# Four-layer transformer trunk with three attention mixers and gated feed-forward blocks

A Trainium2 kernel in Tile, and a series of changes to it. Each change is traced through the code, then its result is given.

The kernel carries 256 tokens of width 1024 through four layers, each a mixer chosen by `MIXER[L]` followed by a gated feed-forward block with a short convolution, all in unrolled Python loops. Weights arrive by DMA two units of 1024 columns at a time, and `split` turns an f32 operand into an F32R `hi` and `lo` so that `mm3` forms a product from three matmuls. TensorE accumulates into PSUM tiles of the tags "mm", "big", "tr" and "ot", which together fill the eight banks; a "big" tile spans two of them. ScalarE does copies, squares and exponentials, while VectorE does the row minima, the scaling and the residual adds. The recorded reads and writes of each tile order the engines, and a tag's next tile waits until a slot's earlier tile has been read.

## The inputs

The reference program's inputs, by name, type and shape:

~~~text
x: float32 [1, 256, 1024]
rel_table: float32 [32, 16]
norm_gains: float32 [4, 4, 1024]
a_w_in: float32 [2, 1024, 9216]
a_w_o: float32 [2, 1024, 1024]
b_w_in: float32 [1, 1024, 1280]
b_sinks: float32 [1, 16]
b_w_o: float32 [1, 1024, 1024]
c_w_in: float32 [1, 1024, 1840]
c_cmp_pos: float32 [1, 2, 32, 64]
c_cmp_w1: float32 [1, 2, 2048, 256]
c_cmp_w2: float32 [1, 2, 256, 64]
c_w_o: float32 [1, 1024, 1024]
ffn_w_up: float32 [4, 1024, 5632]
ffn_conv_w: float32 [4, 3, 5632]
ffn_conv_b: float32 [4, 5632]
ffn_w_down: float32 [4, 2816, 1024]
~~~

## The kernel

This version passes the check below.

~~~python
import math
from contextlib import ExitStack
import numpy as np
import concourse.bass as bass
import concourse.tile as tile
from concourse import mybir
from concourse.masks import make_identity
F32 = mybir.dt.float32
F32R = mybir.dt.float32r
BF16 = mybir.dt.bfloat16
AF = mybir.ActivationFunctionType
ALU = mybir.AluOpType
AX = mybir.AxisListType
PSUM = bass.MemoryType.PSUM
DRAM = bass.MemoryType.DRAM
P = 128
D = 1024
KB = D // P
S = 256
H = 16
HD = 64
NPAIR = H // 2
DEPTH = 4
N_MIXERS = 3
D_FF = 2816
NFF = D_FF // P
NUM_BUCKETS = 32
MAX_DISTANCE = 2048
EPS = 1e-6
BIG = 1e30
DILATIONS = ((128, 1), (512, 4), (2048, 16))
NVAR = 5
RB = 384
SCALE = 0.125
UNIT = 1024
U = 2
AHEAD = 8
FREE = 4
MIXER = [i % N_MIXERS for i in range(DEPTH)]
def unit_cols(w, cols):
    return w[:, cols].reshape(KB, P, -1).transpose(1, 0, 2).reshape(P, -1)
def tok_units(w):
    blocks = w.reshape(KB, P, 512).transpose(1, 0, 2)
    return [blocks[:, 2 * i : 2 * i + 2].reshape(P, -1) for i in range(4)]
def a_units(w_in, w_o):
    HQ = H * HD
    out = []
    def qk(hp):
        for g in range(3):
            for i in range(2):
                c0 = (g * 3 + i) * HQ + hp * P
                out.append(unit_cols(w_in, slice(c0, c0 + P)))
    def v(hp):
        for g in range(3):
            c0 = (g * 3 + 2) * HQ + hp * P
            both = w_in[:, c0 : c0 + 2 * P].reshape(KB, P, 2 * P).transpose(1, 0, 2)
            for half in range(2):
                out.append(both[:, 4 * half : 4 * half + 4].reshape(P, -1))
    for hp in range(0, NPAIR, 2):
        if hp + 2 < NPAIR:
            v(hp)
        qk(hp)
        qk(hp + 1)
    v(NPAIR - 2)
    out += [w_o[k * P : (k + 1) * P] for k in range(KB)]
    return out
def pair_cols(r):
    return np.concatenate([np.arange(r * HD, (r + 1) * HD), np.arange((8 + r) * HD, (9 + r) * HD)])
def b_units(w_in, w_o):
    HQ = H * HD
    out = tok_units(w_in[:, np.concatenate([pair_cols(r) for r in range(4)])])
    out += [unit_cols(w_in, slice(HQ + i * P, HQ + (i + 1) * P)) for i in range(2)]
    out += [unit_cols(w_in, pair_cols(r)) for r in range(4, NPAIR)]
    out += [w_o[pair_cols(r)] for r in range(NPAIR)]
    return out
def c_units(w_in, w1, w_o):
    HQ = H * HD
    kv = [slice(HQ + i * P, HQ + (i + 1) * P) for i in range(6)]
    out = tok_units(w_in[:, np.concatenate([pair_cols(r) for r in range(4)])])
    out += [unit_cols(w_in, kv[0]), unit_cols(w_in, kv[1])]
    for i in range(2):
        blocks = w1[i].reshape(16, P, 256)
        for c in range(4):
            out.append(blocks[4 * c : 4 * c + 4].transpose(1, 0, 2).reshape(P, -1))
    out += [unit_cols(w_in, kv[2]), unit_cols(w_in, kv[4])]
    both = np.concatenate([w_in[:, kv[3]], w_in[:, kv[5]]], 1).reshape(KB, P, 2 * P).transpose(1, 0, 2)
    for half in range(2):
        out.append(both[:, 4 * half : 4 * half + 4].reshape(P, -1))
    gate = np.zeros((D, P), w_in.dtype)
    gate[:, : 3 * H] = w_in[:, HQ + 6 * P :]
    out.append(unit_cols(gate, slice(0, P)))
    out += [unit_cols(w_in, pair_cols(r)) for r in range(4, NPAIR)]
    out += [w_o[pair_cols(r)] for r in range(NPAIR)]
    return out
def ff_units(w_up, w_down):
    out = tok_units(np.concatenate([w_up[:, c : c + P] for c in (0, D_FF, P, D_FF + P)], 1))
    for i in range(2, NFF):
        out.append(unit_cols(w_up, slice(i * P, (i + 1) * P)))
        out.append(unit_cols(w_up, slice(D_FF + i * P, D_FF + (i + 1) * P)))
    out += [w_down[k * P : (k + 1) * P] for k in range(NFF)]
    return out
def pack_weights(t, layers):
    units = []
    for i in layers:
        j = i // N_MIXERS
        if MIXER[i] == 0:
            units += a_units(t["a_w_in"][j], t["a_w_o"][j])
        elif MIXER[i] == 1:
            units += b_units(t["b_w_in"][j], t["b_w_o"][j])
        else:
            units += c_units(t["c_w_in"][j], t["c_cmp_w1"][j], t["c_w_o"][j])
        units += ff_units(t["ffn_w_up"][i], t["ffn_w_down"][i])
    if len(units) % U:
        units.append(np.zeros_like(units[0]))
    n = len(units) // U
    packed = np.empty((n, P, U, UNIT), np.float32)
    for k, u in enumerate(units):
        packed[k // U, :, k % U] = u
    return packed.reshape(n, P, U * UNIT)
def pack_conv(conv_w, conv_b):
    both = np.concatenate([conv_w, conv_b[:, None]], 1)
    return both.reshape(DEPTH, 4, 2, NFF, P).transpose(0, 4, 3, 2, 1).reshape(DEPTH, P, NFF * 8)
def t5_bucket(d):
    max_exact = NUM_BUCKETS // 2
    df = np.maximum(d, 1).astype(np.float32)
    large = max_exact + (
        np.log(df / np.float32(max_exact)) / np.float32(math.log(MAX_DISTANCE / max_exact)) * np.float32(NUM_BUCKETS - max_exact)
    ).astype(np.int32)
    large = np.minimum(large, NUM_BUCKETS - 1)
    return np.where(d < max_exact, d, large)
def shape_constants():
    onehot = np.zeros((64, NVAR, RB), np.float32)
    d = np.arange(RB) - 127
    bucket = t5_bucket(np.maximum(d, 0))
    for v in range(NVAR):
        if v < 3:
            window, dil = DILATIONS[v]
            ok = (d >= 0) & (d % dil == 0) & (d <= window)
        elif v == 3:
            ok = (d >= 0) & (d <= 127)
        else:
            ok = d >= 0
        for i in range(RB):
            if ok[i]:
                onehot[bucket[i], v, i] = 1.0 / SCALE
            else:
                onehot[NUM_BUCKETS, v, i] = -BIG / SCALE
    pos = np.arange(S).reshape(2, P).T
    valid = (16 * np.arange(16) + 31)[None, None] <= pos[:, :, None]
    mask_c = np.where(valid, 0.0, BIG).astype(np.float32)
    mask_c = np.broadcast_to(mask_c[:, :, None], (P, 2, 8, 16)).reshape(P, 256)
    any_c = np.broadcast_to((pos >= 31).astype(np.float32)[:, :, None], (P, 2, 8)).reshape(P, 16)
    slot = (np.arange(P)[:, None] // 16 == np.arange(8)[None]).astype(np.float32)
    return onehot.reshape(64, NVAR * RB), np.concatenate([mask_c, any_c, slot], 1).copy()
class Trunk:
    def __init__(self, ctx, tc, ins, out, layers):
        self.tc, self.nc, self.ctx, self.ins, self.out, self.layers = tc, tc.nc, ctx, ins, out, layers
        nc = self.nc
        def pool(name, bufs=1, space=None):
            kw = {} if space is None else {"space": space}
            return ctx.enter_context(tc.tile_pool(name=name, bufs=bufs, **kw))
        self.const = pool("const")
        self.work = pool("work")
        self.small = pool("small", 8)
        self.wpool = pool("weights")
        self.dram = pool("scratch", 1, DRAM)
        self.psum = pool("psum", 1, PSUM)
        self.unit = 0
        self.behind = None
        self.pool_every = 0
        self.n_ps = 0
    def ps_mm(self, name):
        return self.psum.tile([P, 512], F32, tag="mm", bufs=2, name=name)
    def ps_big(self, name):
        return self.psum.tile([P, 2, 512], F32, tag="big", bufs=1, name=name)
    def ps_tr(self, name):
        return self.psum.tile([P, 512], F32, tag="tr", bufs=2, name=name)
    def ps_ot(self, name):
        return self.psum.tile([P, 512], F32, tag="ot", bufs=2, name=name)
    def ps_y(self, t, name):
        if t == 0:
            y = self.ps_big(f"y0_{name}")
            return [y[:, i] for i in range(2)]
        return [self.ps_ot(f"y1_{i}_{name}") for i in range(2)]
    def split(self, hi, lo, src, engine=None):
        self.nc.scalar.activation(hi, src, AF.Copy)
        (engine or self.nc.vector).tensor_tensor(lo, src, hi.bitcast(F32), op=ALU.subtract)
    def next_unit(self):
        nc = self.nc
        u = self.unit
        self.unit += 1
        c, j = divmod(u, U)
        if j == 0:
            self.raw = self.wpool.tile([P, U * UNIT], F32, tag="raw", bufs=2, name=f"raw{c}")
            nc.sync.dma_start(self.raw, self.ins["weights"][c])
        hi = self.wpool.tile([P, UNIT], F32R, tag="wh", bufs=8, name=f"wh{u}")
        lo = self.wpool.tile([P, UNIT], F32R, tag="wl", bufs=8, name=f"wl{u}")
        with ExitStack() as ctx:
            if self.behind is not None and u >= self.behind[0]:
                for ins in self.behind[1]:
                    ctx.enter_context(self.tc.issue_after(ins))
                if u >= self.behind[0] + AHEAD:
                    self.behind = None
            pool = self.pool_every and u % self.pool_every == 0
            self.split(hi, lo, self.raw[:, j * UNIT : (j + 1) * UNIT], nc.gpsimd if pool else None)
        return hi, lo
    def mm3(self, out, lhs, rhs, start, stop):
        lh, ll = lhs
        rh, rl = rhs
        mm = self.nc.tensor.matmul
        mm(out, lh, rh, start=start, stop=False)
        mm(out, lh, rl, start=False, stop=False)
        mm(out, ll, rh, start=False, stop=stop)
    def setup(self):
        nc, ins = self.nc, self.ins
        self.h = [self.const.tile([P, D], F32, name=f"h{t}") for t in range(2)]
        for t in range(2):
            nc.sync.dma_start(self.h[t], ins["x"][t * P : (t + 1) * P])
        self.ident = self.const.tile([P, P], F32, name="ident")
        make_identity(nc, self.ident)
        self.neg_half = self.const.tile([P, 1], F32, name="neg_half")
        nc.gpsimd.memset(self.neg_half, -0.5)
        self.cst = self.const.tile([P, 280], F32, name="cst")
        nc.sync.dma_start(self.cst, ins["masks"])
    def bias_setup(self):
        nc, ins = self.nc, self.ins
        self.rows = self.dram.tile([H, NVAR * RB], F32, name="rows")
        with self.tc.tile_pool(name="setup", bufs=1) as sp:
            onehot = sp.tile([64, NVAR * RB], F32, name="onehot")
            nc.sync.dma_start(onehot, ins["onehot"])
            table = sp.tile([64, 32], F32, name="table")
            nc.gpsimd.memset(table, 1.0)
            nc.sync.dma_start(table[:NUM_BUCKETS, :H], ins["rel_table"])
            rows = sp.tile([H, NVAR * RB], F32, name="rows_sb")
            for i in range(4):
                n = NVAR * RB // 4
                ps = self.ps_mm(f"rows_ps{i}")
                nc.tensor.matmul(ps[:32, :n], table, onehot[:, i * n : (i + 1) * n], start=True, stop=True)
                nc.vector.tensor_copy(rows[:, i * n : (i + 1) * n], ps[:H, :n])
            nc.sync.dma_start(self.rows, rows)
    def toeplitz(self, dst, head, var, nvar):
        base = self.rows[0:1, 0:1]
        src = bass.AP(base.tensor, base.offset + head * NVAR * RB + var * RB, [[1, P], [RB, nvar], [1, S]])
        self.nc.sync.dma_start(dst, src)
    def rstd(self, ms, name):
        nc = self.nc
        v = self.small.tile([P, 1], F32, tag="v", name=f"v_{name}")
        nc.vector.tensor_scalar(v, ms[:, 0:1], ms[:, 1:2], EPS, op0=ALU.add, op1=ALU.add)
        r = self.small.tile([P, 1], F32, tag="r", name=f"r_{name}")
        nc.gpsimd.tensor_tensor(r, v, self.neg_half, op=ALU.pow)
        return r
    def gain(self, layer, n):
        g = self.work.tile([P, D], F32, tag="gain", bufs=2, name=f"gain{layer}_{n}")
        row = self.ins["norm_gains"][layer, n : n + 1]
        self.nc.sync.dma_start(g, bass.AP(row.tensor, row.offset, [[0, P], [1, D]]))
        return g
    def mean_square(self, halves, name):
        ms = self.small.tile([P, 2], F32, tag="ms", name=f"ms_{name}")
        for i, x in enumerate(halves):
            junk = self.work.tile([P, 512], BF16, tag="junk", bufs=1, name=f"junk_{name}_{i}")
            last = self.nc.scalar.activation(junk, x, AF.Square, scale=D**-0.5, accum_out=ms[:, i : i + 1])
        return ms, last
    def post_norm(self, t, y, g, name):
        nc = self.nc
        ms, _ = self.mean_square(y, name)
        z = self.work.tile([P, 2, 512], F32, tag="z", bufs=2, name=f"z_{name}")
        for i in range(2):
            nc.vector.tensor_tensor(z[:, i], y[i], g[:, i * 512 : (i + 1) * 512], op=ALU.mult)
        r = self.rstd(ms, name)
        for i in range(2):
            h = self.h[t][:, i * 512 : (i + 1) * 512]
            nc.vector.scalar_tensor_tensor(h, in0=z[:, i], scalar=r, in1=h, op0=ALU.mult, op1=ALU.add)
    def pre_norm(self, t, g, name):
        nc = self.nc
        h = [self.h[t][:, i * 512 : (i + 1) * 512] for i in range(2)]
        ms, sq = self.mean_square(h, name)
        z = self.work.tile([P, D], F32, tag="z", bufs=2, name=f"z_{name}")
        zh = [z[:, i * 512 : (i + 1) * 512] for i in range(2)]
        for i in range(2):
            nc.vector.tensor_tensor(zh[i], h[i], g[:, i * 512 : (i + 1) * 512], op=ALU.mult)
        r = self.rstd(ms, name)
        for i in range(2):
            last = nc.vector.tensor_scalar(zh[i], zh[i], r, None, op0=ALU.mult)
        if t == 1:
            self.behind = (self.unit + FREE, [sq.ins, last.ins])
        return z
    def transpose_in(self, t, z, yT, name):
        nc = self.nc
        for half in range(2):
            ps = self.ps_tr(f"zT_{name}_{half}")
            for j in range(4):
                k = 4 * half + j
                nc.tensor.transpose(ps[:, j * P : (j + 1) * P], z[:, k * P : (k + 1) * P], self.ident)
            src = ps.rearrange("p (k q) -> p k q", k=4)
            dst = [y[:, 4 * half : 4 * half + 4, t * P : (t + 1) * P] for y in yT]
            nc.scalar.activation(dst[0], src, AF.Copy)
            nc.vector.tensor_tensor(dst[1], src, dst[0].bitcast(F32), op=ALU.subtract)
    def new_yT(self, name):
        return [self.work.tile([P, KB, S], F32R, tag=f"yT{i}", bufs=1, name=f"yT{i}_{name}") for i in range(2)]
    def proj(self, out, yT, unit):
        hi, lo = (u.rearrange("p (k n) -> p k n", k=KB) for u in unit)
        for k in range(KB):
            self.mm3(out, (hi[:, k], lo[:, k]), (yT[0][:, k], yT[1][:, k]), k == 0, k == KB - 1)
    def proj_tok(self, t, out, yT, units, nk=4):
        for u, unit in enumerate(units):
            hi, lo = (w.rearrange("p (k n) -> p k n", k=nk) for w in unit)
            for k in range(nk):
                kb = u * nk + k
                x = [y[:, kb, t * P : (t + 1) * P] for y in yT]
                self.mm3(out, x, (hi[:, k], lo[:, k]), kb == 0, kb == len(units) * nk - 1)
    def early(self, yT, outs, late):
        nc = self.nc
        units = [self.next_unit() for _ in range(4)]
        both = self.ps_big(f"early{self.unit}")
        for t in range(2):
            if t == 1:
                late()
            ps = both[:, t]
            for u, unit in enumerate(units):
                hi, lo = (w.rearrange("p (k n) -> p k n", k=2) for w in unit)
                for k in range(2):
                    kb = 2 * u + k
                    x = [y[:, kb, t * P : (t + 1) * P] for y in yT]
                    self.mm3(ps, x, (hi[:, k], lo[:, k]), kb == 0, kb == KB - 1)
            tok = self.work.tile([P, 512], F32, tag="z", bufs=2, name=f"tok{self.unit}_{t}")
            nc.scalar.activation(tok, ps, AF.Copy)
            for n in range(4):
                nc.tensor.transpose(outs[n][:, t * P : (t + 1) * P], tok[:, n * P : (n + 1) * P], self.ident)
    def rows_mm(self, y, xT, k, unit, start, stop):
        for half in range(2):
            sl = slice(half * 512, half * 512 + 512)
            self.mm3(y[half], xT, (unit[0][:, sl], unit[1][:, sl]), start, stop)
    def qk(self, out, q, k):
        self.mm3(out, q, k, True, True)
    @staticmethod
    def backwards(x):
        ap = [list(a) for a in x.ap]
        return bass.AP(x.tensor, x.offset + ap[-1][1] - 1, ap[:-1] + [[-1, ap[-1][1]]])
    def stats(self, n, name):
        return [self.small.tile([P, n], F32, tag=f"{w}{n}", bufs=6, name=f"{w}_{name}") for w in ("nm", "den")]
    def exps(self, p, s, bias, st, c, floor=BIG):
        nc = self.nc
        nm, den = (x[:, c : c + 1] for x in st)
        nc.vector.tensor_tensor_reduce(p, s, self.backwards(bias), -SCALE, floor, ALU.add, ALU.min, nm)
        nc.scalar.activation(p, p, AF.Exp, bias=nm, scale=-1.0, accum_out=den)
    def scale(self, p, rden, c, more=None):
        if more is None:
            self.nc.vector.tensor_scalar(p, p, rden[:, c : c + 1], None, op0=ALU.mult)
        else:
            self.nc.vector.tensor_scalar(p, p, rden[:, c : c + 1], more, op0=ALU.mult, op1=ALU.mult)
    def p_transposed(self, p0, p1, name):
        nc = self.nc
        ps = self.ps_tr(f"pT_{name}")
        nc.tensor.transpose(ps[:, 0:P], p1[:, P : 2 * P], self.ident)
        nc.tensor.transpose(ps[:, P : 2 * P], p0, self.ident)
        nc.tensor.transpose(ps[:, 2 * P : 3 * P], p1[:, 0:P], self.ident)
        pt = self.pts[self.n_pt % len(self.pts)]
        self.n_pt += 1
        self.split(pt[0][:, P:], pt[1][:, P:], ps[:, : 3 * P])
        return pt
    def pv(self, out, v, pt, start, stop):
        mm = self.nc.tensor.matmul
        for kt in range(2):
            sl = slice(0, S) if kt else slice(S, 2 * S)
            for i in range(2):
                mm(out, v[kt], pt[i][:, sl], start=start and kt == 0 and i == 0, stop=stop and kt == 1 and i == 1)
    def fold(self, o, a, ps, name):
        nc = self.nc
        me, other = slice(64 * a, 64 * a + 64), slice(64 - 64 * a, 128 - 64 * a)
        tmp = self.att.tile([P, S], F32, tag="tmp", bufs=2, name=f"tmp_{name}")
        nc.scalar.activation(tmp[me], ps[other, :S], AF.Copy)
        nc.vector.tensor_tensor(o[me], ps[me, :S], tmp[me], op=ALU.add)
    def att_begin(self):
        self.att_ctx = ExitStack()
        self.att = self.att_ctx.enter_context(self.tc.tile_pool(name="att", bufs=1))
        self.oT = [self.att.tile([P, NPAIR, S], F32R, name=f"oT{i}") for i in range(2)]
        self.pts = [[self.att.tile([P, 2 * S], F32R, name=f"pt{n}_{i}") for i in range(2)] for n in range(2)]
        for pt in self.pts:
            for x in pt:
                self.nc.gpsimd.memset(x[:, :P].bitcast(F32), 0.0)
        self.n_pt = 0
    def p_tiles(self, ng, name):
        p0 = self.att.tile([P, ng, P], F32, tag="p0", bufs=4, name=f"p0_{name}")
        p1 = self.att.tile([P, ng, S], F32, tag="p1", bufs=4, name=f"p1_{name}")
        return p0, p1
    def o_done(self, hp, o):
        self.split(self.oT[0][:, hp], self.oT[1][:, hp], o)
    def out_proj(self, g, name):
        units = [self.next_unit() for _ in range(NPAIR)]
        y = [None, None]
        def part(t, k):
            if y[t] is None:
                y[t] = self.ps_y(t, name)
            x = [o[:, k, t * P : (t + 1) * P] for o in self.oT]
            self.rows_mm(y[t], x, k, units[k], k == 0, k == NPAIR - 1)
        return part, y
    def mixer_a(self, yT, L, finish, late):
        nc = self.nc
        self.att_begin()
        att = self.att
        qkt, vt = {}, {}
        def proj_qk(hp):
            for g in range(3):
                ps = self.ps_mm(f"qk{L}_{hp}_{g}")
                for i in range(2):
                    self.proj(ps[:, i * S : (i + 1) * S], yT, self.next_unit())
                hi = att.tile([P, 2, S], F32R, tag="qkh", bufs=4, name=f"qkh{L}_{hp}_{g}")
                lo = att.tile([P, 2, S], F32R, tag="qkl", bufs=4, name=f"qkl{L}_{hp}_{g}")
                self.split(hi.rearrange("p a b -> p (a b)"), lo.rearrange("p a b -> p (a b)"), ps)
                qkt[hp, g] = (hi, lo)
        def proj_v(hp, late=None):
            units = [[self.next_unit() for _ in range(2)] for g in range(3)]
            tiles = [(self.ps_mm, self.ps_mm, (lambda n: self.ps_big(n)[:, 0]) if late else self.ps_mm)[g](f"v{L}_{hp}_{g}") for g in range(3)]
            if late:
                for t in range(2):
                    if t == 1:
                        late()
                    for g in range(3):
                        self.proj_tok(t, tiles[g][:, t * S : (t + 1) * S], yT, units[g])
            for g in range(3):
                if not late:
                    for t in range(2):
                        self.proj_tok(t, tiles[g][:, t * S : (t + 1) * S], yT, units[g])
                v = att.tile([P, 8, P], F32R, tag="v", bufs=4, name=f"vt{L}_{hp}_{g}")
                self.split(v[:, :, :HD], v[:, :, HD:], tiles[g].rearrange("p (a b) -> p a b", b=HD))
                vt[hp, g] = vt[hp + 1, g] = v
        probs = {}
        def attend_s(hp):
            for a in range(2):
                name = f"{L}_{hp}_{a}"
                bias = self.work.tile([P, 3, S], F32, tag="bias", bufs=2, name=f"bias{name}")
                self.toeplitz(bias, 2 * hp + a, 0, 3)
                rows = slice(64 * a, 64 * a + 64)
                pp = self.p_tiles(3, name)
                st = self.stats(2, name)
                for t in range(2):
                    s = self.ps_big(f"s{name}_{t}").rearrange("p a (c b) -> p (a c) b", c=2)
                    for g in range(3):
                        q = [x[rows, 0, t * P : (t + 1) * P] for x in qkt[hp, g]]
                        k = [x[rows, 1] for x in qkt[hp, g]]
                        self.qk(s[:, g], q, k)
                    n = (t + 1) * P
                    self.exps(pp[t], s[:, :3, :n], bias[:, :, :n], st, t)
                nc.vector.reciprocal(st[1], st[1])
                for t in range(2):
                    self.scale(pp[t], st[1], t)
                probs[hp, a] = pp
        def attend_pv(hp):
            o = att.tile([P, S], F32, tag="o", bufs=1, name=f"o{L}_{hp}")
            for a in range(2):
                name = f"{L}_{hp}_{a}"
                pp = probs.pop((hp, a))
                ps = self.ps_ot(f"ot{name}")
                for g in range(3):
                    pt = self.p_transposed(pp[0][:, g], pp[1][:, g], f"{name}_{g}")
                    c = 2 * (hp % 2) + a
                    v = [vt[hp, g][:, kt * 4 + c] for kt in range(2)]
                    self.pv(ps[:, :S], v, pt, g == 0, g == 2)
                self.fold(o, a, ps, name)
            self.o_done(hp, o)
        proj_v(0, late)
        proj_qk(0)
        for hp in range(NPAIR - 2):
            attend_s(hp)
            attend_pv(hp)
            if hp % 2 == 1 and hp + 1 < NPAIR - 2:
                proj_v(hp + 1)
            proj_qk(hp + 1)
        attend_s(NPAIR - 2)
        proj_qk(NPAIR - 1)
        attend_s(NPAIR - 1)
        proj_v(NPAIR - 2)
        part, y = self.out_proj(None, f"o{L}")
        attend_pv(NPAIR - 2)
        attend_pv(NPAIR - 1)
        for k in range(NPAIR):
            part(0, k)
        finish(0, y)
        for k in range(NPAIR):
            part(1, k)
        finish(1, y)
        self.att_ctx.close()
    def proj_pair(self, yT, r, q):
        ps = self.ps_mm(f"q{self.unit}")
        for i in range(2):
            self.proj(ps[:, i * S : (i + 1) * S], yT, self.next_unit())
        self.q_done(q, r, ps)
    def q_done(self, q, r, ps):
        self.split(*(x[:, r : r + 2].rearrange("p a b -> p (a b)") for x in q), ps)
    def ps_s(self, big, name):
        if big:
            s = self.ps_big(f"s{name}")
            return [s[:, i] for i in range(2)]
        return [self.ps_mm(f"s{name}_{i}") for i in range(2)]
    def early_q(self, yT, q, late):
        tiles = [self.ps_mm(f"q{self.unit}_{r}") for r in range(2)]
        self.early(yT, [x[:, i * S : (i + 1) * S] for x in tiles for i in range(2)], late)
        for r in range(2):
            self.q_done(q, 2 * r, tiles[r])
    def pairs(self, yT, q, attend_s, attend_pv, L, finish):
        part, y, done = None, None, 0
        for r in range(NPAIR):
            attend_s(r)
            if r in (1, 3):
                self.proj_pair(yT, r + 3, q)
            if r == 4:
                part, y = self.out_proj(None, f"o{L}")
            if r >= 1:
                attend_pv(r - 1)
            while part and done < r - 1:
                part(0, done)
                done += 1
        attend_pv(NPAIR - 1)
        for k in range(done, NPAIR):
            part(0, k)
        finish(0, y)
        for k in range(NPAIR):
            part(1, k)
        finish(1, y)
        self.att_ctx.close()
    def mixer_b(self, yT, L, finish, late):
        nc, ins = self.nc, self.ins
        self.att_begin()
        att = self.att
        sink = att.tile([P, H], F32, name="sink")
        row = ins["b_sinks"][L // N_MIXERS : L // N_MIXERS + 1]
        nc.sync.dma_start(sink, bass.AP(row.tensor, row.offset, [[0, P], [1, H]]))
        nsink = att.tile([P, H], F32, name="nsink")
        nc.vector.tensor_scalar(nsink, sink, -1.0, None, op0=ALU.mult)
        q = [att.tile([P, NPAIR, S], F32R, name=f"q{i}") for i in range(2)]
        self.early_q(yT, q, late)
        ps = self.ps_mm(f"kv{L}")
        for i in range(2):
            self.proj(ps[:, i * S : (i + 1) * S], yT, self.next_unit())
        kt = [att.tile([P, S], F32R, name=f"k{i}") for i in range(2)]
        self.split(kt[0], kt[1], ps[:, :S])
        vT = att.tile([P, S], F32, name="vT")
        nc.vector.tensor_copy(vT, ps[:, S:])
        ps = self.ps_tr(f"vtr{L}")
        for t in range(2):
            nc.tensor.transpose(ps[:, t * P : (t + 1) * P], vT[:, t * P : (t + 1) * P], self.ident)
        v = att.tile([P, 4, P], F32R, name="v")
        self.split(v[:, :, :HD], v[:, :, HD:], ps[:, :S].rearrange("p (a b) -> p a b", b=HD))
        probs = {}
        def attend_s(r):
            name = f"{L}_{r}"
            st = self.stats(4, name)
            ss = self.ps_s(r % 2 == 0 and r <= 4, name)
            for a in range(2):
                head = r + 8 * a
                bias = self.work.tile([P, 3, S], F32, tag="bias", bufs=2, name=f"bias{name}_{a}")
                self.toeplitz(bias[:, :1], head, 3, 1)
                rows = slice(64 * a, 64 * a + 64)
                pp = self.p_tiles(1, f"{name}_{a}")
                s = ss[a].rearrange("p (t k) -> p t k", t=2)
                for t in range(2):
                    self.qk(s[:, t], [x[rows, r, t * P : (t + 1) * P] for x in q], [x[rows] for x in kt])
                for t in range(2):
                    n = (t + 1) * P
                    self.exps(pp[t][:, 0], s[:, t, :n], bias[:, 0, :n], st, 2 * a + t, nsink[:, head : head + 1])
                probs[r, a] = pp
            e = self.small.tile([P, 4], F32, tag="e", bufs=4, name=f"e_{name}")
            both = sink[:, r : r + 1]
            both = bass.AP(both.tensor, both.offset, [list(both.ap[0]), [8, 2], [0, 2]])
            nc.vector.tensor_tensor(e.rearrange("p (a t) -> p a t", a=2), st[0].rearrange("p (a t) -> p a t", a=2), both, op=ALU.add)
            nc.scalar.activation(e, e, AF.Exp)
            nc.vector.tensor_tensor(st[1], st[1], e, op=ALU.add)
            nc.vector.reciprocal(st[1], st[1])
            for a in range(2):
                for t in range(2):
                    self.scale(probs[r, a][t][:, 0], st[1], 2 * a + t)
        def attend_pv(r):
            o = att.tile([P, S], F32, tag="o", bufs=1, name=f"o{L}_{r}")
            for a in range(2):
                name = f"{L}_{r}_{a}"
                pp = probs.pop((r, a))
                pt = self.p_transposed(pp[0][:, 0], pp[1][:, 0], name)
                ps = self.ps_ot(f"ot{name}")
                self.pv(ps[:, :S], [v[:, 2 * k + a] for k in range(2)], pt, True, True)
                self.fold(o, a, ps, name)
            self.o_done(r, o)
        self.pairs(yT, q, attend_s, attend_pv, L, finish)
    def compress(self, att, yT, L, kc, vc, slot):
        nc, ins = self.nc, self.ins
        posT = att.tile([P, 2, 32], F32, name="posT")
        nc.sync.dma_start(posT, ins["cmp_pos"])
        w2 = att.tile([P, 2, 2, P], F32, name="w2")
        nc.sync.dma_start(w2, ins["cmp_w2"])
        ps = self.ps_mm(f"cc{L}")
        for i in range(2):
            self.proj(ps[:, i * S : (i + 1) * S], yT, self.next_unit())
        cT = att.tile([P, 2, S + 32], F32, name="cT")
        nc.gpsimd.memset(cT[:, :, S:], 0.0)
        nc.scalar.activation(cT[:, :, :S], ps.rearrange("p (a b) -> p a b", a=2), AF.Copy)
        hid = att.tile([32, 2, 256], F32, name="hid")
        for i in range(2):
            xf = att.tile([P, 16, 2, 16], F32, tag="xf", bufs=2, name=f"xf{i}")
            for g in range(2):
                gp = slice(64 * g, 64 * g + 64)
                for jj in range(2):
                    win = cT[gp, i, jj : jj + 2 * 16].rearrange("p (m e) -> p m e", e=2)[:, :, 0:1]
                    src = bass.AP(win.tensor, win.offset, [list(win.ap[0]), [2, 16], [16, 16]])
                    pos = posT[gp, i].rearrange("p (m e) -> p m e", e=2)[:, :, jj : jj + 1]
                    pos = bass.AP(pos.tensor, pos.offset, [list(pos.ap[0]), [2, 16], [0, 16]])
                    nc.vector.tensor_tensor(xf[64 * jj : 64 * jj + 64, :, g], src, pos, op=ALU.add)
            xs = [att.tile([P, 16, 32], F32R, tag=f"xs{j}", bufs=2, name=f"xs{i}_{j}") for j in range(2)]
            self.split(xs[0], xs[1], xf.rearrange("p m g c -> p m (g c)"))
            ps = self.ps_ot(f"hid{L}_{i}")
            for c in range(4):
                hi, lo = (u.rearrange("p (k n) -> p k n", k=4) for u in self.next_unit())
                for k in range(4):
                    m = 4 * c + k
                    self.mm3(ps[:32, :256], (xs[0][:, m], xs[1][:, m]), (hi[:, k], lo[:, k]), m == 0, m == 15)
            nc.scalar.activation(hid[:, i], ps[:32, :256], AF.Gelu_apprx_tanh)
        ps = self.ps_tr(f"hidT{L}")
        for i in range(2):
            for k in range(2):
                n = 2 * i + k
                nc.tensor.transpose(ps[:, n * 32 : (n + 1) * 32], hid[:, i, k * P : (k + 1) * P], self.ident[:32, :32])
        hidT = att.tile([P, 2, 32], F32, name="hidT")
        nc.scalar.activation(hidT.rearrange("p a b -> p (a b)"), ps[:, :64], AF.Copy)
        hidV = att.tile([P, 2, 4, 32], F32, name="hidV")
        for k in range(2):
            src = ps[:, 64 + 32 * k : 96 + 32 * k]
            src = bass.AP(src.tensor, src.offset, [list(src.ap[0]), [0, 4], [1, 32]])
            nc.vector.tensor_copy(hidV[:, k], src)
        ps = self.ps_ot(f"cmp{L}")
        for k in range(2):
            nc.tensor.matmul(ps[:, 0:32], w2[:, 0, k], hidT[:, k], start=k == 0, stop=k == 1)
        ps2 = self.ps_tr(f"cmp2{L}")
        for k in range(2):
            nc.tensor.matmul(ps2[:, 0:64], hidV[:, k].rearrange("p a b -> p (a b)"), w2[:, 1, k, :HD], start=k == 0, stop=k == 1)
        for g in range(2):
            sl = (slice(64 * g, 64 * g + 64), slice(16 * g, 16 * g + 16))
            self.split(kc[0][sl], kc[1][sl], ps[sl])
        vhl = att.tile([P, P], F32R, name="vhl")
        self.split(vhl[:, :HD], vhl[:, HD:], ps2[:, :HD])
        for n in range(8):
            nc.vector.tensor_scalar(vc[:, n], vhl.bitcast(F32), slot[:, n : n + 1], None, op0=ALU.mult)
    def mixer_c(self, yT, L, finish, late):
        nc, ins = self.nc, self.ins
        self.att_begin()
        att = self.att
        slot = self.cst[:, 272:280]
        kc = [att.tile([P, 32], F32R, name=f"kc{i}") for i in range(2)]
        for x in kc:
            nc.gpsimd.memset(x.bitcast(F32), 0.0)
        vc = att.tile([P, 8, P], F32R, name="vc")
        q = [att.tile([P, NPAIR, S], F32R, name=f"q{i}") for i in range(2)]
        self.early_q(yT, q, late)
        with self.tc.tile_pool(name="cmp", bufs=1) as cp:
            self.compress(cp, yT, L, kc, vc, slot)
        att = self.att = self.att_ctx.enter_context(self.tc.tile_pool(name="att2", bufs=1))
        ps = self.ps_mm(f"kk{L}")
        for i in range(2):
            self.proj(ps[:, i * S : (i + 1) * S], yT, self.next_unit())
        kt = [att.tile([P, 2, S], F32R, name=f"k{i}") for i in range(2)]
        self.split(kt[0].rearrange("p a b -> p (a b)"), kt[1].rearrange("p a b -> p (a b)"), ps)
        units = [self.next_unit() for _ in range(2)]
        ps = self.ps_mm(f"v{L}")
        for t in range(2):
            self.proj_tok(t, ps[:, t * S : (t + 1) * S], yT, units)
        v = att.tile([P, 8, P], F32R, name="v")
        self.split(v[:, :, :HD], v[:, :, HD:], ps.rearrange("p (a b) -> p a b", b=HD))
        ps = self.ps_mm(f"g{L}")
        self.proj(ps[:, :S], yT, self.next_unit())
        gT = att.tile([P, S], F32, name="gT")
        nc.scalar.activation(gT, ps[:, :S], AF.Tanh, scale=0.5)
        ps = self.ps_tr(f"gt{L}")
        for t in range(2):
            nc.tensor.transpose(ps[:, t * P : (t + 1) * P], gT[:, t * P : (t + 1) * P], self.ident)
        gate = att.tile([P, 2, P], F32, name="gate")
        nc.vector.tensor_scalar(gate.rearrange("p a b -> p (a b)"), ps[:, :S], 0.5, 0.5, op0=ALU.mult, op1=ALU.add)
        pcs, probs = {}, {}
        def compressed(c):
            lT = att.tile([P, S], F32, tag="lT", bufs=1, name=f"lT{c}")
            for j in range(4):
                r = 4 * c + j
                ps = self.ps_ot(f"lc{L}_{r}")
                self.mm3(ps[:32, :S], kc, [x[:, r] for x in q], True, True)
                nc.scalar.activation(lT[32 * j : 32 * j + 32], ps[:32, :S], AF.Copy)
            ps = self.ps_tr(f"lt{L}_{c}")
            for t in range(2):
                nc.tensor.transpose(ps[:, t * P : (t + 1) * P], lT[:, t * P : (t + 1) * P], self.ident)
            n = att.tile([P, 2, 8, 16], F32, tag="nc", bufs=1, name=f"nc{c}")
            flat = n.rearrange("p t s c -> p (t s c)")
            nc.vector.scalar_tensor_tensor(flat, in0=ps[:, :S], scalar=-SCALE, in1=self.cst[:, :256], op0=ALU.mult, op1=ALU.add)
            n16 = n.rearrange("p t s c -> p (t s) c")
            m = self.small.tile([P, 16], F32, tag="m16", bufs=2, name=f"mc{c}")
            nc.vector.tensor_reduce(m, n16, axis=AX.X, op=ALU.min)
            mb = bass.AP(m.tensor, m.offset, [list(m.ap[0]), [1, 16], [0, 16]])
            nc.vector.tensor_tensor(n16, n16, mb, op=ALU.subtract)
            nc.scalar.activation(flat, flat, AF.Exp, scale=-1.0)
            den = self.small.tile([P, 16], F32, tag="d16", bufs=2, name=f"dc{c}")
            nc.vector.tensor_reduce(den, n16, axis=AX.X, op=ALU.add)
            nc.vector.reciprocal(den, den)
            nc.vector.tensor_tensor(den, den, self.cst[:, 256:272], op=ALU.mult)
            d4 = den.rearrange("p (t r g) -> p t r g", t=2, r=4)
            for t in range(2):
                gsel = gate[:, t, 4 * c : 4 * c + 4]
                gsel = bass.AP(gsel.tensor, gsel.offset, [list(gsel.ap[0]), [1, 4], [8, 2]])
                nc.vector.tensor_tensor(d4[:, t], d4[:, t], gsel, op=ALU.mult)
            db = bass.AP(den.tensor, den.offset, [list(den.ap[0]), [1, 16], [0, 16]])
            nc.vector.tensor_tensor(n16, n16, db, op=ALU.mult)
            ps = self.ps_tr(f"pc{L}_{c}")
            for t in range(2):
                nc.tensor.transpose(ps[:, t * P : (t + 1) * P], flat[:, t * P : (t + 1) * P], self.ident)
            pc = [att.tile([P, S], F32R, tag=f"pc{i}", bufs=2, name=f"pc{c}_{i}") for i in range(2)]
            self.split(pc[0], pc[1], ps[:, :S])
            pcs[c] = pc
        def attend_s(r):
            if r % 4 == 0:
                compressed(r // 4)
            for a in range(2):
                name = f"{L}_{r}_{a}"
                head = r + 8 * a
                bias = self.work.tile([P, 3, S], F32, tag="bias", bufs=2, name=f"bias{name}")
                self.toeplitz(bias[:, :1], head, 4, 1)
                rows = slice(64 * a, 64 * a + 64)
                pp = self.p_tiles(2, name)
                st = self.stats(4, name)
                ss = self.ps_s(a == 0 and r <= 4, name)
                for t in range(2):
                    s = ss[t].rearrange("p (b k) -> p b k", b=2)
                    n = (t + 1) * P
                    for br in range(2):
                        self.qk(s[:, br], [x[rows, r, t * P : (t + 1) * P] for x in q], [x[rows, br] for x in kt])
                    for br in range(2):
                        self.exps(pp[t][:, br], s[:, br, :n], bias[:, 0, :n], st, 2 * t + br)
                nc.vector.reciprocal(st[1], st[1])
                for t in range(2):
                    for br in range(2):
                        c = (br + 1) * H + head
                        self.scale(pp[t][:, br], st[1], 2 * t + br, gate[:, t, c : c + 1])
                probs[r, a] = pp
        def attend_pv(r):
            o = att.tile([P, S], F32, tag="o", bufs=1, name=f"o{L}_{r}")
            for a in range(2):
                name = f"{L}_{r}_{a}"
                pp = probs.pop((r, a))
                ps = self.ps_ot(f"ot{name}")
                pc = pcs[r // 4]
                n = 2 * (r % 4) + a
                for i in range(2):
                    nc.tensor.matmul(ps[:, :S], vc[:, n], pc[i], start=i == 0, stop=False)
                for br in range(2):
                    pt = self.p_transposed(pp[0][:, br], pp[1][:, br], f"{name}_{br}")
                    self.pv(ps[:, :S], [v[:, 4 * k + 2 * br + a] for k in range(2)], pt, False, br == 1)
                self.fold(o, a, ps, name)
            self.o_done(r, o)
        self.pairs(yT, q, attend_s, attend_pv, L, finish)
    def ffn(self, yT, L, finish, late):
        nc = self.nc
        HOLD = 8
        with self.tc.tile_pool(name="ffn", bufs=1) as fp:
            cw = fp.tile([P, NFF, 2, 4], F32, name="cw")
            nc.sync.dma_start(cw, self.ins["conv"][L])
            act = [fp.tile([P, NFF, S], F32R, name=f"act{i}") for i in range(2)]
            def activate(i, ps):
                c = fp.tile([P, 2, S], F32, tag="c", bufs=2, name=f"c{L}_{i}")
                for j in range(2):
                    u = ps[:, j * S : (j + 1) * S]
                    w = [cw[:, i, j, k : k + 1] for k in range(4)]
                    nc.scalar.activation(c[:, j], u, AF.Identity, bias=w[3], scale=w[2])
                    for k in (1, 0):
                        n = 2 - k
                        nc.vector.scalar_tensor_tensor(
                            c[:, j, n:], in0=u[:, : S - n], scalar=w[k], in1=c[:, j, n:], op0=ALU.mult, op1=ALU.add
                        )
                g = fp.tile([P, S], F32, tag="g", bufs=2, name=f"g{L}_{i}")
                nc.scalar.activation(g, c[:, 0], AF.Gelu_apprx_tanh)
                nc.vector.tensor_tensor(g, g, c[:, 1], op=ALU.mult)
                self.split(act[0][:, i], act[1][:, i], g)
            tiles = [self.ps_mm(f"up{L}_{i}") for i in range(2)]
            self.early(yT, [x[:, j * S : (j + 1) * S] for x in tiles for j in range(2)], late)
            for i in range(2):
                activate(i, tiles[i])
            for i in range(2, NFF):
                ps = (self.ps_tr, self.ps_tr, self.ps_mm, self.ps_mm)[i % 4](f"up{L}_{i}")
                for j in range(2):
                    self.proj(ps[:, j * S : (j + 1) * S], yT, self.next_unit())
                activate(i, ps)
            y = [self.ps_y(t, f"ff{L}") for t in range(2)]
            def part(t, k, unit):
                x = [a[:, k, t * P : (t + 1) * P] for a in act]
                self.rows_mm(y[t], x, k, unit, k == 0, k == NFF - 1)
            for k in range(NFF - HOLD):
                unit = self.next_unit()
                part(0, k, unit)
                part(1, k, unit)
            units = [self.next_unit() for _ in range(HOLD)]
            for t in range(2):
                for k in range(HOLD):
                    part(t, NFF - HOLD + k, units[k])
                finish(t, y)
    def run(self):
        nc = self.nc
        self.setup()
        state = {}
        def enter(t, L, n):
            if t == 0:
                state["yT"] = self.new_yT(f"{L}_{n}")
                state["gain"] = self.gain(L, n)
            return self.pre_norm(t, state["gain"], f"pre{L}_{n}_{t}")
        first = self.layers[0]
        z = [enter(t, first, 0) for t in range(2)]
        name = f"{first}_0"
        self.bias_setup()
        for n, L in enumerate(self.layers):
            for sub in range(2):
                yT, zs, was = state["yT"], z, name
                self.transpose_in(0, zs[0], yT, f"{was}_0")
                def late():
                    self.transpose_in(1, zs[1], yT, f"{was}_1")
                z = []
                last = n == len(self.layers) - 1 and sub == 1
                nxt = (L, 2) if sub == 0 else (self.layers[n + 1], 0) if not last else None
                post = {}
                def finish(t, y):
                    if t == 0:
                        post["g"] = self.gain(L, 1 + 2 * sub)
                    self.post_norm(t, y[t], post["g"], f"post{L}_{sub}_{t}")
                    if nxt:
                        z.append(enter(t, *nxt))
                    else:
                        nc.sync.dma_start(self.out[0, t * P : (t + 1) * P], self.h[t])
                if sub == 1:
                    self.ffn(yT, L, finish, late)
                else:
                    (self.mixer_a, self.mixer_b, self.mixer_c)[MIXER[L]](yT, L, finish, late)
                if nxt:
                    name = f"{nxt[0]}_{nxt[1]}"
def trunk_kernel(tc, ins, out, layers=tuple(range(DEPTH))):
    with ExitStack() as ctx:
        Trunk(ctx, tc, ins, out, layers).run()
def lay_out(inputs, layers=tuple(range(DEPTH))):
    t = {k: np.asarray(v) for k, v in inputs.items()}
    onehot, masks = shape_constants()
    posT = t["c_cmp_pos"][0].transpose(2, 0, 1)
    w2 = t["c_cmp_w2"][0].reshape(2, 2, P, HD).transpose(2, 0, 1, 3)
    return {
        "x": t["x"][0],
        "rel_table": t["rel_table"],
        "norm_gains": t["norm_gains"],
        "b_sinks": t["b_sinks"],
        "cmp_pos": np.concatenate([posT, posT], 0),
        "cmp_w2": np.concatenate([w2, w2], 3),
        "conv": pack_conv(t["ffn_conv_w"], t["ffn_conv_b"]),
        "weights": pack_weights(t, layers),
        "onehot": onehot,
        "masks": masks,
    }
def kernel(**inputs):
    import concourse.bacc as _bacc
    import concourse.tile as _tile
    from concourse.bass_utils import run_bass_kernel_spmd as _run
    nc = _bacc.Bacc("TRN2", target_bir_lowering=False, num_devices=1)
    arrays, aps = {}, {}
    for name, a in lay_out(inputs).items():
        a = np.ascontiguousarray(a)
        arrays[f"in_{name}_dram"] = a
        aps[name] = nc.dram_tensor(f"in_{name}_dram", a.shape, mybir.dt.from_np(a.dtype), kind="ExternalInput").ap()
    out = nc.dram_tensor("out_0_dram", (1, S, D), F32, kind="ExternalOutput").ap()
    with _tile.TileContext(nc) as tc:
        trunk_kernel(tc, aps, out)
    r = _run(nc, [arrays], core_ids=[0])
    return r.results[0]["out_0_dram"]
~~~

## The check

Each version is built for the chip and then run in the instruction-level simulator with its race detector on. The run must end, and the outputs must be finite and agree with the reference within bounds. A version can fail by a data race (a PSUM bank conflict among them), a semaphore race, a deadlock, NaN or inf, wrong values, a read of memory that it has not written, or a refusal by the build. The simulator fills memory that was never written with NaN and refuses most reads of bytes that still belong to an earlier tile. Tile gives a tile its slot at its first write; tiles of one tag take their slots in the order in which the code first writes them, while other ready work may be reordered; a deadlock over slots is found when the kernel is built.

## Change 1, to the kernel above

~~~diff
--- before.py
+++ after.py
@@ -172,16 +172,11 @@
     def ps_mm(self, name):
         return self.psum.tile([P, 512], F32, tag="mm", bufs=2, name=name)
     def ps_big(self, name):
-        return self.psum.tile([P, 2, 512], F32, tag="big", bufs=1, name=name)
+        return self.psum.tile([P, 2, 512], F32, tag="big", bufs=2, name=name)
     def ps_tr(self, name):
-        return self.psum.tile([P, 512], F32, tag="tr", bufs=2, name=name)
+        return self.psum.tile([P, 512], F32, tag="tr", bufs=1, name=name)
     def ps_ot(self, name):
-        return self.psum.tile([P, 512], F32, tag="ot", bufs=2, name=name)
-    def ps_y(self, t, name):
-        if t == 0:
-            y = self.ps_big(f"y0_{name}")
-            return [y[:, i] for i in range(2)]
-        return [self.ps_ot(f"y1_{i}_{name}") for i in range(2)]
+        return self.psum.tile([P, 512], F32, tag="ot", bufs=1, name=name)
     def split(self, hi, lo, src, engine=None):
         self.nc.scalar.activation(hi, src, AF.Copy)
         (engine or self.nc.vector).tensor_tensor(lo, src, hi.bitcast(F32), op=ALU.subtract)
@@ -262,10 +257,10 @@
         return ms, last
     def post_norm(self, t, y, g, name):
         nc = self.nc
-        ms, _ = self.mean_square(y, name)
+        ms, _ = self.mean_square([y[:, i] for i in range(2)], name)
         z = self.work.tile([P, 2, 512], F32, tag="z", bufs=2, name=f"z_{name}")
         for i in range(2):
-            nc.vector.tensor_tensor(z[:, i], y[i], g[:, i * 512 : (i + 1) * 512], op=ALU.mult)
+            nc.vector.tensor_tensor(z[:, i], y[:, i], g[:, i * 512 : (i + 1) * 512], op=ALU.mult)
         r = self.rstd(ms, name)
         for i in range(2):
             h = self.h[t][:, i * 512 : (i + 1) * 512]
@@ -286,8 +281,9 @@
         return z
     def transpose_in(self, t, z, yT, name):
         nc = self.nc
+        big = self.ps_big(f"zT_{name}")
         for half in range(2):
-            ps = self.ps_tr(f"zT_{name}_{half}")
+            ps = big[:, half]
             for j in range(4):
                 k = 4 * half + j
                 nc.tensor.transpose(ps[:, j * P : (j + 1) * P], z[:, k * P : (k + 1) * P], self.ident)
@@ -311,11 +307,10 @@
     def early(self, yT, outs, late):
         nc = self.nc
         units = [self.next_unit() for _ in range(4)]
-        both = self.ps_big(f"early{self.unit}")
         for t in range(2):
             if t == 1:
                 late()
-            ps = both[:, t]
+            ps = (self.ps_tr, self.ps_ot)[t](f"early{self.unit}_{t}")
             for u, unit in enumerate(units):
                 hi, lo = (w.rearrange("p (k n) -> p k n", k=2) for w in unit)
                 for k in range(2):
@@ -329,7 +324,7 @@
     def rows_mm(self, y, xT, k, unit, start, stop):
         for half in range(2):
             sl = slice(half * 512, half * 512 + 512)
-            self.mm3(y[half], xT, (unit[0][:, sl], unit[1][:, sl]), start, stop)
+            self.mm3(y[:, half], xT, (unit[0][:, sl], unit[1][:, sl]), start, stop)
     def qk(self, out, q, k):
         self.mm3(out, q, k, True, True)
     @staticmethod
@@ -390,7 +385,7 @@
         y = [None, None]
         def part(t, k):
             if y[t] is None:
-                y[t] = self.ps_y(t, name)
+                y[t] = self.ps_big(f"y{t}_{name}")
             x = [o[:, k, t * P : (t + 1) * P] for o in self.oT]
             self.rows_mm(y[t], x, k, units[k], k == 0, k == NPAIR - 1)
         return part, y
@@ -545,16 +540,15 @@
         def attend_s(r):
             name = f"{L}_{r}"
             st = self.stats(4, name)
-            ss = self.ps_s(r % 2 == 0 and r <= 4, name)
             for a in range(2):
                 head = r + 8 * a
                 bias = self.work.tile([P, 3, S], F32, tag="bias", bufs=2, name=f"bias{name}_{a}")
                 self.toeplitz(bias[:, :1], head, 3, 1)
                 rows = slice(64 * a, 64 * a + 64)
                 pp = self.p_tiles(1, f"{name}_{a}")
-                s = ss[a].rearrange("p (t k) -> p t k", t=2)
+                s = self.ps_big(f"s{name}_{a}")
                 for t in range(2):
-                    self.qk(s[:, t], [x[rows, r, t * P : (t + 1) * P] for x in q], [x[rows] for x in kt])
+                    self.qk(s[:, t, :S], [x[rows, r, t * P : (t + 1) * P] for x in q], [x[rows] for x in kt])
                 for t in range(2):
                     n = (t + 1) * P
                     self.exps(pp[t][:, 0], s[:, t, :n], bias[:, 0, :n], st, 2 * a + t, nsink[:, head : head + 1])
@@ -719,12 +713,11 @@
                 rows = slice(64 * a, 64 * a + 64)
                 pp = self.p_tiles(2, name)
                 st = self.stats(4, name)
-                ss = self.ps_s(a == 0 and r <= 4, name)
                 for t in range(2):
-                    s = ss[t].rearrange("p (b k) -> p b k", b=2)
+                    s = self.ps_big(f"s{name}_{t}")
                     n = (t + 1) * P
                     for br in range(2):
-                        self.qk(s[:, br], [x[rows, r, t * P : (t + 1) * P] for x in q], [x[rows, br] for x in kt])
+                        self.qk(s[:, br, :S], [x[rows, r, t * P : (t + 1) * P] for x in q], [x[rows, br] for x in kt])
                     for br in range(2):
                         self.exps(pp[t][:, br], s[:, br, :n], bias[:, 0, :n], st, 2 * t + br)
                 nc.vector.reciprocal(st[1], st[1])
@@ -776,11 +769,11 @@
             for i in range(2):
                 activate(i, tiles[i])
             for i in range(2, NFF):
-                ps = (self.ps_tr, self.ps_tr, self.ps_mm, self.ps_mm)[i % 4](f"up{L}_{i}")
+                ps = (self.ps_tr, self.ps_ot, self.ps_mm, self.ps_mm)[i % 4](f"up{L}_{i}")
                 for j in range(2):
                     self.proj(ps[:, j * S : (j + 1) * S], yT, self.next_unit())
                 activate(i, ps)
-            y = [self.ps_y(t, f"ff{L}") for t in range(2)]
+            y = [self.ps_big(f"ffy{t}_{L}") for t in range(2)]
             def part(t, k, unit):
                 x = [a[:, k, t * P : (t + 1) * P] for a in act]
                 self.rows_mm(y[t], x, k, unit, k == 0, k == NFF - 1)
~~~

The change redivides PSUM, giving "big" two slots and "tr" and "ot" one each, and moves score, output and `transpose_in` tiles to `ps_big` and `early` tiles to `ps_tr` and `ps_ot`. Two things are to be checked: whether `attend_s` score tiles always obtain a "big" slot while `pairs` keeps `y[0]` open, and whether each "tr" and "ot" tile is fully read before its tag's next first write.

The tags take 2 + 2·2 + 1 + 1 = 8 banks, all of PSUM. In `pairs`, `part(0, 0)` first writes `y[0]` at `r == 4`, and `finish(0, y)` reads it after the last `attend_pv`. Between them stand the scores of r = 5, 6 and 7: six "big" tiles in `mixer_b`, twelve in `mixer_c`. Each is filled by `qk` and read by its own `exps`, which needs nothing of `y[0]`. A tile takes any free slot of its tag, so they pass in turn through the second slot. In `mixer_a`, the late value tile holds one slot while `late()` uses the other.

`early` copies its "tr" tile and then its "ot" tile to `tok`, and `transpose_in` now uses "big". In `attend_pv` each "ot" tile ends in `fold`, and each "tr" tile of `p_transposed` in `split`, before the tag's next. The copies to `hidT` and `hidV` precede `cmp2`. In `ffn` each tile from `ps_tr` or `ps_ot` is read out by its `activate`, and `compressed` reads each of its tiles by a copy, a `scalar_tensor_tensor` or a `split`, before the next of that tag.

Every `y` is now a [P, 2, 512] tile, which `y[:, half]` and `y[:, i]` cut into banks, so every sum is read whole.

Verdict: it passes the check.

Result: the version passed the check.

## Change 2, to the kernel above

~~~diff
--- before.py
+++ after.py
@@ -390,7 +390,7 @@
         y = [None, None]
         def part(t, k):
             if y[t] is None:
-                y[t] = self.ps_y(t, name)
+                y[t] = self.ps_big(f"y{t}_{name}")
             x = [o[:, k, t * P : (t + 1) * P] for o in self.oT]
             self.rows_mm(y[t], x, k, units[k], k == 0, k == NPAIR - 1)
         return part, y
~~~

The change makes `part` in `out_proj` take each `y[t]` from `ps_big` as one tile instead of the list of two banks that `ps_y` returns. Two things are to be checked: whether `y[half]` in `rows_mm` and `y[i]` in `post_norm` each name a [P, 512] bank, and whether the single "big" slot is released by `finish(0, y)` without waiting on `part(1, k)`.

`ps_big` returns one tile of shape [P, 2, 512], partitions first, whereas `ps_y` gives a Python list of two banks. `rows_mm` still passes `y[half]` as the matmul output. On the list that picks a bank; on the tile an integer in first position picks one partition and leaves [2, 512]. The stationary operand is `o[:, k, t * P : (t + 1) * P]`, 128 columns wide, so the product has 128 output partitions. The output offered has a leading axis of 2. The first call to meet this is `part(0, k)` with k = 0 in `mixer_a`, the mixer of layer 0.

`post_norm` holds the same fault, since `mean_square(y, name)` and `y[i]` also walk the partition axis, but `finish(0, y)` follows eight `part(0, k)` calls.

As for the slot, `finish(0, y)` stands before every `part(1, k)`, and its reads of `y[0]` need nothing of `y[1]`, so there is no circle over "big". Slots are handed out once the code has been traced, and tracing stops at that first matmul.

Verdict: the build refuses it.

Result: the version was refused by the build.

~~~text
AssertionError: matmul output partition dimension mismatch: expected 128 (lhsT free dimension), but got 2
  line 477, in mixer_a: part(0, k)
  line 395, in part: self.rows_mm(y[t], x, k, units[k], k == 0, k == NPAIR - 1)
  line 332, in rows_mm: self.mm3(y[half], xT, (unit[0][:, sl], unit[1][:, sl]), start, stop)
  line 211, in mm3: mm(out, lh, rh, start=start, stop=False)
~~~

## Change 3, to the kernel above

~~~diff
--- before.py
+++ after.py
@@ -315,7 +315,7 @@
         for t in range(2):
             if t == 1:
                 late()
-            ps = both[:, t]
+            ps = (self.ps_tr, self.ps_ot)[t](f"early{self.unit}_{t}")
             for u, unit in enumerate(units):
                 hi, lo = (w.rearrange("p (k n) -> p k n", k=2) for w in unit)
                 for k in range(2):
@@ -329,7 +329,7 @@
     def rows_mm(self, y, xT, k, unit, start, stop):
         for half in range(2):
             sl = slice(half * 512, half * 512 + 512)
-            self.mm3(y[half], xT, (unit[0][:, sl], unit[1][:, sl]), start, stop)
+            self.mm3(y[:, half], xT, (unit[0][:, sl], unit[1][:, sl]), start, stop)
     def qk(self, out, q, k):
         self.mm3(out, q, k, True, True)
     @staticmethod
@@ -390,7 +390,7 @@
         y = [None, None]
         def part(t, k):
             if y[t] is None:
-                y[t] = self.ps_y(t, name)
+                y[t] = self.ps_big(f"y{t}_{name}")
             x = [o[:, k, t * P : (t + 1) * P] for o in self.oT]
             self.rows_mm(y[t], x, k, units[k], k == 0, k == NPAIR - 1)
         return part, y
~~~

The change moves `early`'s accumulators to `ps_tr` and `ps_ot`, takes `out_proj`'s `y[t]` from `ps_big`, and indexes `y[:, half]` in `rows_mm`. Two things are to be checked: whether every `y` that `out_proj` and `ffn` pass to `rows_mm` and `post_norm` supports the indexing used there, and whether `early`'s "tr" tile is read out before `late()` opens its own "tr" tiles.

In `out_proj`, `y[t]` is a [P, 2, 512] tile, and `y[:, half]` keeps its 128 partitions and picks a bank, so the eight `part(0, k)` calls of `mixer_a` are well formed. `finish(0, y)` then hands the tile to `post_norm`, whose body still reads `ms, _ = self.mean_square(y, name)`. There `for i, x in enumerate(halves)` steps along the first axis of the tile, which is the partitions, so `x` is [2, 512]. The activation writes `junk`, which is [P, 512]. Its output has 128 partitions and its input 2, and no such instruction can be built.

`ffn` holds a second fault: its `y[t]` comes from `ps_y` and is a list, which `y[:, half]` cannot index. Layer 0 calls `mixer_a` before `ffn`, so `post_norm` is met first.

`early` copies its "tr" tile to `tok` before `late()`, which leaves both "tr" slots to `transpose_in`; that place holds. `mixer_a` does not call `early`, so the build stops in `mean_square` before reaching it.

Verdict: the build refuses it.

Result: the version was refused by the build.

~~~text
AssertionError: activation partition size mismatch: AP[0] has 128 partitions, AP[1] has 2 partitions
  line 478, in mixer_a: finish(0, y)
  line 822, in finish: self.post_norm(t, y[t], post["g"], f"post{L}_{sub}_{t}")
  line 265, in post_norm: ms, _ = self.mean_square(y, name)
  line 261, in mean_square: last = self.nc.scalar.activation(junk, x, AF.Square, scale=D**-0.5, accum_out=ms[:, i : i + 1])
~~~

## Change 4, on top of change 1

~~~diff
--- before.py
+++ after.py
@@ -405,7 +405,7 @@
                 qkt[hp, g] = (hi, lo)
         def proj_v(hp, late=None):
             units = [[self.next_unit() for _ in range(2)] for g in range(3)]
-            tiles = [(self.ps_mm, self.ps_mm, (lambda n: self.ps_big(n)[:, 0]) if late else self.ps_mm)[g](f"v{L}_{hp}_{g}") for g in range(3)]
+            tiles = [(self.ps_mm, self.ps_mm, self.ps_tr if late else self.ps_mm)[g](f"v{L}_{hp}_{g}") for g in range(3)]
             if late:
                 for t in range(2):
                     if t == 1:
@@ -482,11 +482,6 @@
         self.q_done(q, r, ps)
     def q_done(self, q, r, ps):
         self.split(*(x[:, r : r + 2].rearrange("p a b -> p (a b)") for x in q), ps)
-    def ps_s(self, big, name):
-        if big:
-            s = self.ps_big(f"s{name}")
-            return [s[:, i] for i in range(2)]
-        return [self.ps_mm(f"s{name}_{i}") for i in range(2)]
     def early_q(self, yT, q, late):
         tiles = [self.ps_mm(f"q{self.unit}_{r}") for r in range(2)]
         self.early(yT, [x[:, i * S : (i + 1) * S] for x in tiles for i in range(2)], late)
~~~

The change takes the third value tile of the late `proj_v` from `ps_tr` instead of half a `ps_big` tile, and deletes `ps_s`. Two things are to be checked: whether nothing between that tile's first write and its `split`, `late()` included, needs the one "tr" slot, and whether no call of `ps_s` remains in `mixer_b` or `mixer_c`.

`proj_v(0, late)` writes columns 0 to 255 of its third tile at t = 0, calls `late()`, writes columns 256 to 511 at t = 1, and then `split` reads all 512. `late()` is `transpose_in`, which in the version it starts from takes `big = self.ps_big(f"zT_{name}")`. The other two value tiles sit in the two "mm" slots, and `proj_tok` opens no tile. No "tr" tile comes before it in layer 0; before layer 3, the last "tr" tile is the `ffn` tile of i = 20, read by `activate`; the next one is in `p_transposed`, after the `split`. One slot is therefore enough.

The two halves share a bank. By the PSUM page of the Trainium skill, a group's first matmul clears the bank's written bits and not its data, and the t = 0 sum is complete by then.

The score tiles come from `s = self.ps_big(f"s{name}_{a}")` in `mixer_b`, from `s = self.ps_big(f"s{name}_{t}")` in `mixer_c`, and from `ps_big` in `mixer_a`. `pairs` and `early_q` do not name `ps_s` either, so its removal leaves every call resolved.

Verdict: it passes the check.

Result: the version passed the check.
